# A change to a kernel

A Trainium2 kernel in Tile for eight cores. Each change is traced through the code before it is run; then its result is given, and at the end why.

## The inputs

From the reference program:

~~~python
D_MODEL = 1024
BATCH = 1
SEQ = 512
DEPTH = 2
GRID_W = 64
CTX_LEN = 256
CONV_WIDTH = 512
CONV_K = 31
N_HEADS = 8
QK_DIM = 64
V_DIM = 2 * QK_DIM
ATTN_WIDTH = N_HEADS * V_DIM
QK_COLS = N_HEADS * 2 * QK_DIM
D_FF = 4 * D_MODEL
ROPE_BASE = 10000.0
N_FREQ_AXIS = QK_DIM // 4
Q_BLOCK = 128
EPS = 1e-6
CONV_OFF = 0
Q_OFF = CONV_OFF + 2 * CONV_WIDTH
K_OFF = Q_OFF + QK_COLS
V_OFF = K_OFF + QK_COLS
GATE_OFF = V_OFF + ATTN_WIDTH
IN_COLS = GATE_OFF + 2 * D_MODEL
kernel_name = "hybrid_conformer_diffattn_dit_block"
_drawn_inputs = setup_float32
def setup_float32(seed: int = 0) -> dict:
    key = jax.random.key(0)
    ks = jax.random.split(key, 26)
    f = jnp.float32
    nrm = lambda k, shape, s: (jax.random.normal(k, shape, f) * s).astype(f)
    return {
        "x": nrm(ks[0], (BATCH, SEQ, D_MODEL), 1.0),
        "c": nrm(ks[1], (BATCH, D_MODEL), 1.0),
        "ctx": nrm(ks[2], (BATCH, CTX_LEN, D_MODEL), 1.0),
        "c_ctx": nrm(ks[3], (D_MODEL,), 1.0),
        "w_ada": nrm(ks[4], (DEPTH, D_MODEL, 6 * D_MODEL), 0.5 * D_MODEL ** -0.5),
        "b_ada": nrm(ks[5], (DEPTH, 6 * D_MODEL), 0.02),
        "norm1_g": 1.0 + nrm(ks[6], (DEPTH, D_MODEL), 0.02),
        "w_in": nrm(ks[7], (DEPTH, D_MODEL, IN_COLS), D_MODEL ** -0.5),
        "b_gate": nrm(ks[8], (DEPTH, 2 * D_MODEL), 0.02),
        "q_norm_g": 1.0 + nrm(ks[9], (DEPTH, QK_DIM), 0.02),
        "k_norm_g": 1.0 + nrm(ks[10], (DEPTH, QK_DIM), 0.02),
        "lam_q": nrm(ks[11], (DEPTH, 2, QK_DIM), 0.1),
        "lam_k": nrm(ks[12], (DEPTH, 2, QK_DIM), 0.1),
        "attn_norm_g": 1.0 + nrm(ks[13], (DEPTH, V_DIM), 0.02),
        "w_dw": nrm(ks[14], (DEPTH, CONV_K, CONV_WIDTH), CONV_K ** -0.5),
        "b_dw": nrm(ks[15], (DEPTH, CONV_WIDTH), 0.02),
        "conv_ln_g": 1.0 + nrm(ks[16], (DEPTH, CONV_WIDTH), 0.02),
        "conv_ln_b": nrm(ks[17], (DEPTH, CONV_WIDTH), 0.02),
        "w_conv_out": nrm(ks[18], (DEPTH, CONV_WIDTH, D_MODEL), CONV_WIDTH ** -0.5),
        "w_attn_out": nrm(ks[19], (DEPTH, ATTN_WIDTH, D_MODEL), ATTN_WIDTH ** -0.5),
        "w_out": nrm(ks[20], (DEPTH, D_MODEL, D_MODEL), D_MODEL ** -0.5),
        "norm2_g": 1.0 + nrm(ks[21], (DEPTH, D_MODEL), 0.02),
        "w_mlp1": nrm(ks[22], (DEPTH, D_MODEL, D_FF), D_MODEL ** -0.5),
        "w_mlp2": nrm(ks[23], (DEPTH, D_FF, D_MODEL), D_FF ** -0.5),
    }
def setup_float32(seed=0):
    import zlib
    import numpy as np
    out = dict(_drawn_inputs(seed))
    spreads = {}
    factors = {'norm1_g': 8.0,
     'b_gate': 8.0,
     'q_norm_g': 8.0,
     'k_norm_g': 8.0,
     'lam_q': 6.775,
     'lam_k': 5.47,
     'attn_norm_g': 8.0,
     'b_dw': 8.0,
     'conv_ln_g': 8.0,
     'conv_ln_b': 8.0,
     'norm2_g': 4.277}
    for name, (base, spread) in spreads.items():
        noise = np.random.default_rng([zlib.crc32(name.encode()), seed]).standard_normal(out[name].shape)
        drawn = base * np.exp(spread * noise) if base else spread * noise
        out[name] = __import__('jax').numpy.asarray(drawn.astype(out[name].dtype))
    for name, factor in factors.items():
        out[name] = (out[name] * factor).astype(out[name].dtype)
    return out
def setup_inputs():
    return {k: jnp.asarray(v).astype(jnp.bfloat16) for k, v in setup_float32(0).items()}
~~~

## The kernel

This version passes the check below. Parts that the changes do not touch are left out, as marked.

~~~python
import math
import numpy as np
import concourse.bass as bass
from concourse import mybir
from concourse.masks import make_identity
bf = mybir.dt.bfloat16
f32 = mybir.dt.float32
f32r = mybir.dt.float32r
i32 = mybir.dt.int32
AF = mybir.ActivationFunctionType
ALU = mybir.AluOpType
AX = mybir.AxisListType
GROUPS = [list(range(8))]
EPS = 1e-6
P = 128
MAGIC = float(0x5F3759DF)
def input_shard_spec():
    eight = ("core_a", "core_b", "hbm")
    return {
        "w_mlp1": (None, None, eight),
        "w_mlp2": (None, eight, None),
        "w_out": (None, None, eight),
# ... lines 23 to 30 left out
def _rope_tables():
    inv = 10000.0 ** (-np.arange(16, dtype=np.float64) / 16)
    t = np.arange(512)
    ang = np.concatenate([(t // 64)[:, None] * inv, (t % 64)[:, None] * inv], -1)
    c, s = np.cos(ang), np.sin(ang)
    tab = np.stack([np.concatenate([c, c], -1), np.concatenate([s, -s], -1)], 1)
    return tab.astype(np.float32)
def kernel(tc, ins, outs):
    nc = tc.nc
    pid = nc.partition_id()
    V, A, T, Gp, S = nc.vector, nc.scalar, nc.tensor, nc.gpsimd, nc.sync
    out = outs[0]
    cp = tc.alloc_tile_pool(name="cp", bufs=1)
    wp = tc.alloc_tile_pool(name="wp", bufs=1)
    wk = tc.alloc_tile_pool(name="wk", bufs=2)
    ps = tc.alloc_tile_pool(name="ps", bufs=2, space=bass.MemoryType.PSUM)
    pools = {}
    def big(name="big"):
        return ps.tile([P, 2, 512], f32, name=name, tag="big", bufs=2)
    def mm(shape, dt=f32, name="mm"):
        return ps.tile(shape, dt, name=name, tag="mm", bufs=2)
    def sm(shape, dt=f32, name="sm"):
        return ps.tile(shape, dt, name=name, tag="sm", bufs=2)
    def gather(dst, src, pat, stream, a2a=False):
        with tc.collective(replica_groups=GROUPS, shared_outs=[dst], sems=1, stream=stream) as cc:
            (recv,) = cc.sems
            kw = {"rearrange": pat} if a2a else {"repeat": pat}
            inc = cc.remote_dma_broadcast_einops(dst, src, remote_sem=recv, **kw)
            cc.wait_inc(recv, inc, acquire=[dst])
    def act(o, i, f, **k):
        return A.activation(o, i, f, **k)
    def tt(o, a, b, op, e=None):
        return (e or V).tensor_tensor(out=o, in0=a, in1=b, op=op)
    def ts(o, a, s1, s2, o1, o2, e=None):
        return (e or V).tensor_scalar(o, a, s1, s2, o1, o2)
    def stt(o, a, s, b, o1, o2):
        return V.scalar_tensor_tensor(out=o, in0=a, scalar=s, in1=b, op0=o1, op1=o2)
    def rsqrt(v, shape):
        y = wk.tile(shape, f32, name="nwy", tag="nwy", bufs=4)
        t = wk.tile(shape, f32, name="nwt", tag="nwt", bufs=4)
        ts(y[:].bitcast(i32), v.bitcast(i32), -0.5, MAGIC, ALU.mult, ALU.add)
        for _ in range(2):
            tt(t[:], y[:], y[:], ALU.mult)
            stt(t[:], t[:], -0.5, v, ALU.mult, ALU.mult)
            stt(y[:], t[:], 1.5, y[:], ALU.add, ALU.mult)
        return y
    free = dict(P=0.0, V=0.0, A=0.0, G=0.0, D=0.0)
    ev = {}
    stages = []
    def add(g, off=0.0, chained=True):
        a = next(g, None)
        if a is not None:
            stages.append([g, off, chained, 0.0, a])
    def place(t, ops):
        for o in ops:
            if isinstance(o, list):
                t = max(place(t, [q]) for q in o)
            elif o[0] == "X":
                t += o[1]
            else:
                s = max(t, free[o[0]])
                free[o[0]] = s + o[1]
                t = s + o[1] + 0.12
        return t
    def first(ops):
        return ops[0][0][0] if isinstance(ops[0], list) else ops[0][0]
    def run_all(until):
        while stages and not (until is not None and all(k in ev for k in until)):
            best = None
            for s in stages:
                needs, ops, _ = s[4]
                if any(k not in ev for k in needs):
                    continue
                t = max([s[3]] + [ev[k] for k in needs])
                t = max(t, free.get(first(ops), 0.0))
                if best is None or t + s[1] < best[0]:
                    best = (t + s[1], t, s)
            assert best is not None, [s[4] for s in stages]
            _, t, s = best
            needs, ops, sig = s[4]
            end = place(t, ops)
            print('ATOM', round(t,2), round(end,2), s[0].__name__, s[0].gi_yieldfrom.__name__ if s[0].gi_yieldfrom else '', ops, needs)
            if s[2]:
                s[3] = end
            for k in sig:
                ev[k] = end
            s[4] = next(s[0], None)
            if s[4] is None:
                stages.remove(s)
    rope_t = nc.inline_tensor(_rope_tables(), name="rope_t")
    cr = cp.tile([16, P], bf, name="cr")
    S.dma_start(cr[0:8, :], ins["c"][0].rearrange("(k p) -> k p", p=P))
    S.dma_start(cr[8:16, :], ins["c_ctx"].rearrange("(k p) -> k p", p=P))
    pre = tc.alloc_tile_pool(name="pre", bufs=1)
    wada_in = ins["w_ada"]
    wada_t = wp.tile([P, 8, 4, P], bf, name="wada_p", tag="ada0")
    wada_p = wada_t[:].rearrange("p k j n -> p (k j n)")[:, 0:2048].rearrange("p (k n) -> p k n", n=256)
    S.dma_start(wada_p, wada_in[0, :, bass.ds(pid * 256, 256)].rearrange("(k p) n -> p k n", p=P))
    xt = [pre.tile([P, 2, 1024], bf, name=f"xt{c}") for c in range(3)]
# ... lines 130 to 132 left out
    crn = cp.tile([24, P], bf, name="crn")
    S.dma_start(crn[0:8, :], ins["norm1_g"][0].rearrange("(k p) -> k p", p=P))
    S.dma_start(crn[8:24, :], ins["b_ada"][0, 0:2048].rearrange("(k p) -> k p", p=P))
    ropet = cp.tile([P, 4, 2, 64], f32, name="ropet")
    gb = cp.tile([P, 2, 2, 64], bf, name="gb")
    lqk = cp.tile([P, 2, 4, 64], bf, name="lqk")
# ... lines 139 to 144 left out
    def colsl(t, i, off):
        return t[i, :, bass.ds(pid * P + off, P)].rearrange("(k p) n -> p k n", p=P)
    W = [dict(), dict()]
    def hold(t):
        V.memset(t[0:1], 0.0)
    def alloc(i, nm, shape, pool=None):
        W[i][nm] = (pool or wp).tile(shape, bf, name=f"{nm}{i}", tag=nm if nm != "ada" else f"ada{i}", bufs=2 if nm in ("m1", "m2") else 1)
        return W[i][nm]
    rows = cp.tile([64, P], bf, name="rows")
    BASE = dict(n1=(0, 1), n2=(2, 1), ada=(4, 6), gate=(16, 2), an=(20, 1), bdw=(22, 1), lng=(24, 1), lnb=(26, 1), dw=(28, 15), dwl=(58, 1))
    def col(q, i, j=0):
        return BASE[q][0] + i * BASE[q][1] + j
    def load_rows():
        S.dma_start(rows[0:2, :], ins["norm1_g"][:, bass.ds(pid * P, P)])
        S.dma_start(rows[2:4, :], ins["norm2_g"][:, :])
        S.dma_start(rows[4:16, :], ins["b_ada"].rearrange("i (j d) -> (i j) d", j=6)[:, bass.ds(pid * P, P)])
        S.dma_start(rows[16:20, :], ins["b_gate"].rearrange("i (j d) -> (i j) d", j=2)[:, bass.ds(pid * P, P)])
        S.dma_start(rows[20:22, :], ins["attn_norm_g"][:, :])
        for n, nm in enumerate(("b_dw", "conv_ln_g", "conv_ln_b")):
            S.dma_start(
                rows[22 + 2 * n : 24 + 2 * n, :].rearrange("o (t c) -> o t c", t=2),
                ins[nm][:, :].unsqueeze(1).to_broadcast([2, 2, 64]),
            )
        for i in range(2):
            S.dma_start(
                rows[28 + 15 * i : 43 + 15 * i, :].rearrange("j (t c) -> j t c", t=2),
                ins["w_dw"][i, 0:30, :].rearrange("(j t) c -> j t c", t=2),
            )
        S.dma_start(rows[58:60, 0:64], ins["w_dw"][:, 30, :])
    ordered = tc.manual_schedule(engines={mybir.EngineType.PE, mybir.EngineType.Activation, mybir.EngineType.DVE})
    with ordered:
        ident = cp.tile([P, P], f32, name="ident")
        make_identity(nc, ident[:])
        identb = cp.tile([P, P], bf, name="identb")
        V.tensor_copy(identb[:], ident[:])
        warm = cp.tile([P, 1], f32, name="warm")
        V.memset(warm[:], 0.0)
        act(warm[:], warm[:], AF.Tanh)
        Gp.memset(rows[:], 0.0)
        onesb = cp.tile([P, 1], bf, name="onesb")
        Gp.memset(onesb[:], 1.0)
        mask2 = cp.tile([P, 2], bf, name="mask2")
        Gp.memset(mask2[:], 0.0)
        Gp.memset(mask2[0:64, 0:1], 1.0)
        Gp.memset(mask2[64:128, 1:2], 1.0)
        ones_r = cp.tile([P, P], f32r, name="ones_r")
        Gp.memset(ones_r[:].bitcast(f32), 1.0)
        oneth = cp.tile([P, 2, P], f32r, name="oneth")
# ... lines 193 to 195 left out
        zx = cp.tile([P, 544], bf, name="zx")
        Gp.memset(zx[:], 0.0)
        zc = cp.tile([P, 288], bf, name="zc")
        Gp.memset(zc[:], 0.0)
        i64b = cp.tile([P, 64], bf, name="i64b")
        Gp.tensor_copy(i64b[0:64, :], ident[0:64, 0:64])
        Gp.tensor_copy(i64b[64:128, :], ident[64:128, 64:128])
        cs = cp.tile([P, 8, 4], bf, name="cs")
        mrecv = cp.tile([P, 8, 2, 2], f32, name="mrecv")
        mod0 = cp.tile([P, 16, 2], f32, name="mod0")
        g1f = cp.tile([P, 8, 2], f32, name="g1f")
        def conditioning():
# ... lines 208 to 210 left out
            cT = cp.tile([P, 16], f32, name="cT")
            cth = cp.tile([P, 16], f32, name="cth")
            V.tensor_copy(cT[:], crp[:])
            act(cth[:], cT[:, 0:16], AF.Tanh, scale=0.5)
            ch = cp.tile([P, 16], f32, name="ch")
# ... lines 216 to 225 left out
            msend = cp.tile([P, 2, 2], f32, name="msend")
            mlo = cp.tile([P, 2, 2], f32, name="mlo")
# ... lines 228 to 233 left out
            for j in range(3):
                S.dma_start(tq[:, :, j * P : j * P + P], colsl(ins["w_in"], 0, 1024 + j * 1024))
            for j, nm in enumerate(("wq", "wk", "wv")):
                ev[nm] = free["D"] + 2.0 + 1.46 * (j + 1)
            free["D"] += 4.4
            direct(0, "conv")
            direct(0, "gate")
            load_rows()
            ev["rows"] = free["D"] + 4.0
            for nm in ("xo", "ada", "co", "ao", "wo"):
                direct(0, nm)
# ... lines 245 to 247 left out
            cN = cp.tile([P, 24], f32, name="cN")
# ... lines 249 to 251 left out
        wqr = pre.tile([P, 8, 384], f32r, name="wqr")
        hxr = pre.tile([P, 8, 768], f32r, name="hxr")
        hxb0 = wp.tile([P, 8, 768], bf, name="hxb0", tag="ada1")
        ssx = pre.tile([P, 3, 2], f32, name="ssx")
        dgx = {}
        def xstat(c):
            yield [f"xt{c}"], [[("A", 1.04), ("V", 1.14)]], [f"ss{c}"]
            junk = pre.tile([P, 1024], bf, name="junk", tag="junk", bufs=2)
            act(junk[:], xt[c][:, 0, :], AF.Square, accum_out=ssx[:, c, 0:1])
            junk2 = pre.tile([P, 1024], bf, name="junk2", tag="junk", bufs=2)
            V.scalar_tensor_tensor(out=junk2[:], in0=xt[c][:, 1, :], scalar=1.0, in1=xt[c][:, 1, :], op0=ALU.mult, op1=ALU.mult, accum_out=ssx[:, c, 1:2])
        def xscale(c0, n):
            m = 2 * n
            yield [f"ss{c0 + q}" for q in range(n)], [("V", 2.0 + 0.4 * n)], [f"dgx{c0 + q}" for q in range(n)]
            v = wk.tile([P, m], f32, name="v0", tag="v0")
            ts(v[:], ssx[:, c0 : c0 + n, :].rearrange("p c t -> p (c t)"), 1.0 / 1024, EPS, ALU.mult, ALU.add)
            r = rsqrt(v[:], [P, m])
            rh = wk.tile([P, m], bf, name="rh", tag="rh")
            rl = wk.tile([P, m], f32, name="rlo", tag="rlo")
            V.tensor_copy(rh[:], r[:])
            tt(rl[:], r[:], rh[:], ALU.subtract)
            for q in range(n):
                dgx[c0 + q] = pre.tile([P, 2, 2, P], bf, name=f"dgx{c0 + q}")
                for t in range(2):
                    V.tensor_scalar_mul(dgx[c0 + q][:, t, 0, :], identb[:], r[:, 2 * q + t : 2 * q + t + 1])
                    V.tensor_scalar_mul(dgx[c0 + q][:, t, 1, :], identb[:], rl[:, 2 * q + t : 2 * q + t + 1])
        def xturn(c):
            st = 1 if c == 2 else 0
            for k2 in range(4):
                yield ["mod0", f"dgx{c}"], [("P", 0.55), [("V", 0.45), ("A", 0.45)]], ([f"hx{c}"] if k2 == 3 else [])
                pt = mm([P, 2, 256], name="xp")
                for kk in range(2):
                    for t in range(2):
                        for q in range(2):
                            T.matmul(
                                pt[:, kk, t * P : t * P + P], xt[c][:, t, (2 * k2 + kk) * P : (2 * k2 + kk + 1) * P], dgx[c][:, t, q, :],
                                start=q == 0, stop=q == 1,
                            )
                for kk in range(2):
                    k = 2 * k2 + kk
                    o = hxr[:, k, c * 256 : c * 256 + 256]
                    if kk == 0:
                        V.tensor_scalar(o, pt[:, kk, :], g1f[:, k, st : st + 1], mod0[:, k, st : st + 1], ALU.mult, ALU.add)
                    else:
                        act(o, pt[:, kk, :], AF.Identity, scale=g1f[:, k, st : st + 1], bias=mod0[:, k, st : st + 1])
            yield [], [("G", 1.9)], [f"hxb{c}"]
            Gp.tensor_copy(hxb0[:, :, c * 256 : c * 256 + 256], hxr[:, :, c * 256 : c * 256 + 256].bitcast(f32))
        def convert_w():
            yield ["wq"], [("V", 0.65)], ["cq"]
            V.tensor_copy(wqr[:, :, 0:P], W[0]["qkv"][:, :, 0:P])
            yield ["wk"], [("V", 0.65)], ["ck"]
            V.tensor_copy(wqr[:, :, P : 2 * P], W[0]["qkv"][:, :, P : 2 * P])
            yield ["wv"], [("A", 0.95)], ["cv"]
            act(wqr[:, :, 2 * P : 3 * P], W[0]["qkv"][:, :, 2 * P : 3 * P], AF.Copy)
        lam_init = [0.8 - 0.6 * math.exp(-0.3 * i) for i in range(2)]
        nlam = cp.tile([P, 2], f32, name="nlam")
        pv = cp.tile([P, 64], f32, name="pv")
        def small_tables():
            yield ["rope"], [("G", 0.6), ("V", 0.35), ("A", 0.15), ("V", 0.8)], ["nlam"]
            lprod = wk.tile([P, 4, 64], f32, name="lprod", tag="ya", bufs=1)
            tt(lprod[:], lqk[:, 0], lqk[:, 1], ALU.mult, Gp)
            lsum = cp.tile([P, 4], f32, name="lsum")
            V.tensor_reduce(lsum[:], lprod[:], AX.X, ALU.add)
            act(lsum[:], lsum[:], AF.Exp)
            for i in range(2):
                tt(nlam[:, i : i + 1], lsum[:, 2 * i + 1 : 2 * i + 2], lsum[:, 2 * i : 2 * i + 1], ALU.subtract)
                V.tensor_scalar_add(nlam[:, i : i + 1], nlam[:, i : i + 1], -lam_init[i])
            yield ["rows"], [("P", 0.1), ("V", 0.15)], ["pv"]
            rowp = sm([P, 64], bf, name="rowp")
            T.transpose(rowp[:], rows[:], identb[0:64, 0:64])
            V.tensor_copy(pv[:], rowp[:])
        ctab, stab, gq, diag, attg, hb = [], [], [], [], [], []
        def rope_tables(i):
            yield ["rope"] + (["qk00", "qk01"] if i else []), [("G", 1.0)], (["g4"] if i == 0 else [])
            g4 = cp.tile([P, 2, 2, 64], f32, name=f"g4{i}")
            for c in range(2):
                Gp.tensor_scalar_mul(g4[:, 0, c, :], gb[:, i, 0, :], 0.125)
                Gp.tensor_copy(g4[:, 1, c, :], gb[:, i, 1, :])
            gq.append(g4)
            yield [], [("G", 5.5)], [f"tab{i}"]
            ct = cp.tile([P, 4, 4, 64], f32, name=f"ct{i}", tag="ct")
            sn = cp.tile([P, 4, 4, 64], f32, name=f"sn{i}", tag="sn")
            g4v = g4[:].rearrange("p a c e -> p (a c) e")
            for t in range(4):
                tt(ct[:, t], g4v, ropet[:, t, 0, :].unsqueeze(1).to_broadcast([P, 4, 64]), ALU.mult, Gp)
                tt(sn[:, t], g4v, ropet[:, t, 1, :].unsqueeze(1).to_broadcast([P, 4, 64]), ALU.mult, Gp)
            ctab.append(ct)
            stab.append(sn)
        def conv_tables(i):
            yield ["pv"], [("V", 0.4), [("V", 1.2), ("G", 3.3)]], [f"dg{i}"]
            hbt = cp.tile([P, 18], f32, name=f"hbt{i}")
            V.tensor_scalar_mul(hbt[:, 0:1], pv[:, col("lng", i) : col("lng", i) + 1], 0.5)
            V.tensor_scalar_mul(hbt[:, 1:2], pv[:, col("lnb", i) : col("lnb", i) + 1], 0.5)
            V.tensor_scalar_mul(hbt[:, 2:17], pv[:, col("dw", i) : col("dw", i) + 15], 0.5)
            V.tensor_scalar_mul(hbt[:, 17:18], pv[:, col("dwl", i) : col("dwl", i) + 1], 0.5)
            ag_ = cp.tile([P, 3], f32, name=f"attg{i}")
            V.tensor_scalar_mul(ag_[:, 0:1], pv[:, col("an", i) : col("an", i) + 1], 1.0 - lam_init[i])
            V.tensor_scalar_mul(ag_[:, 1:3], pv[:, col("gate", i) : col("gate", i) + 2], 0.5)
            dg = cp.tile([P, 16, 64], bf, name=f"dg{i}", tag="dg")
            for j in range(16):
                (V if j % 2 else Gp).tensor_scalar_mul(dg[:, j, :], i64b[:], hbt[:, 2 + j : 3 + j])
            diag.append(dg)
            attg.append(ag_)
            hb.append(hbt)
        modo = [cp.tile([P, 6, 2], f32, name=f"modo{i}") for i in range(2)]
        gxh = [cp.tile([P, 2], f32, name=f"gxh{i}") for i in range(2)]
        g2p = [cp.tile([P, 2], f32, name=f"g2p{i}") for i in range(2)]
        g1p = cp.tile([P, 2], f32, name="g1p")
        def own_mods(i, j0):
            for j in range(j0, 6, 2):
                yield [f"ada{i}{j + 1}", "pv"], [("P", 0.8), ("V", 0.4)], ([f"mods{i}"] if j == 4 else [])
                po = sm([P, 2, 4], name="po")
                for jj in range(2):
                    for k in range(8):
                        T.matmul(po[:, jj, :], W[i]["ada"][:, k, j + jj - j0, :], cs[:, k, :], start=k == 0, stop=k == 7)
                lo = wk.tile([P, 2, 2], f32, name="mlo2", tag="mlo2", bufs=2)
                tt(lo[:], po[:, :, 2:4], pv[:, col("ada", i, j) : col("ada", i, j) + 2].unsqueeze(2).to_broadcast([P, 2, 2]), ALU.add)
                tt(modo[i][:, j : j + 2, :], po[:, :, 0:2], lo[:], ALU.add)
            V.tensor_scalar_mul(gxh[i][:], modo[i][:, 2, :], 0.5)
            ts(g2p[i][:], modo[i][:, 4, :], 1.0, pv[:, col("n2", i) : col("n2", i) + 1], ALU.add, ALU.mult)
            if i == 1:
                ts(g1p[:], modo[i][:, 1, :], 1.0, pv[:, col("n1", i) : col("n1", i) + 1], ALU.add, ALU.mult)
        xown = cp.tile([P, 768], f32, name="xown0")
        xo = pre.tile([P, 6, P], bf, name="xo")
        xcur = {c: xown[:, c * 256 : c * 256 + 256] for c in range(3)}
        def own_x():
            yield ["xo"], [("P", 0.5), ("A", 0.8)], ["xown"]
            xop = mm([P, 768], bf, name="xop")
            for t in range(6):
                T.transpose(xop[:, t * P : t * P + P], xo[:, t, :], identb[:])
            act(xown[:], xop[:], AF.Copy)
# ... lines 383 to 409 left out
        def make(i, nm):
            shape, cost, f = parts(i, nm)
            t = None if shape is None else alloc(i, nm, shape, pools["mid"] if nm in ("m1", "m2") else None)
            return f(t)
        def direct(i, nm):
            cost = parts(i, nm)[1]
            for dst, src, key in make(i, nm):
                S.dma_start(dst, src)
                free["D"] += cost
                ev[key] = free["D"] + 2.0
        def paced(i, nm, need):
            cost = parts(i, nm)[1]
            yield need, [("D", cost), ("X", 2.0)], ["_ld"]
            ld = make(i, nm)
            for k, (dst, src, key) in enumerate(ld):
# ... lines 425 to 431 left out
                if k == len(ld) - 1 or nm == "ada":
                    ev[key] = free["D"] + 2.0
        def gtile(c, name):
            return pools["mid"].tile([P, 8, 256], bf, name=name, tag=f"gt{c}", bufs=2)
        SEND = [("X", 0.75), ("D", 1.46), ("X", 0.35)]
        TINY = [("X", 0.6), ("D", 0.03), ("X", 0.6)]
        def qkv(i, c, hx, w):
            need = ["cq", "ck", "cv", f"hx{c}", "tab0"] if i == 0 else ["qkvw1", f"hg1{c}", "tab1", "v0_5"]
            if c == 2 and i == 0:
                need = need[:-1] + ["g4"]
            yield need, [("P", 3.2), ("A", 0.48), ("V", 1.9 if c < 2 else 1.3), ("V", 1.5), ("V", 0.7)], []
            pq = big()
            w = w or W[i]["qkv"]
            for t in range(2):
                for k in range(8):
                    T.matmul(pq[:, t, 0:384], hx(k, t), w[:, k, :], start=k == 0, stop=k == 7)
            sq = wk.tile([P, 2, 256], f32, name="sq", tag="sq", bufs=1)
            act(sq[:], pq[:, :, 0:256], AF.Square)
            act(vt[:, 2 * c : 2 * c + 2, :], pq[:, :, 256:384], AF.Copy)
            qa = wk.tile([P, 2, 256], f32, name="qa", tag="qa", bufs=2)
            if c < 2:
                qb = wk.tile([P, 2, 256], f32, name="qb", tag="qb", bufs=1)
                ct = ctab[i][:, 2 * c : 2 * c + 2].rearrange("p t a e -> p t (a e)")
                sn = stab[i][:, 2 * c : 2 * c + 2].rearrange("p t a (h e) -> p t a h e", h=2)
                tt(qa[:], pq[:, :, 0:256], ct, ALU.mult)
                pv4 = pq[:, :, 0:256].rearrange("p t (a h e) -> p t a h e", h=2, e=32)
                qb4 = qb[:].rearrange("p t (a h e) -> p t a h e", h=2, e=32)
                for h in range(2):
                    tt(qb4[:, :, :, h, :], pv4[:, :, :, 1 - h, :], sn[:, :, :, 1 - h, :], ALU.mult)
                tt(qa[:], qa[:], qb[:], ALU.add, Gp)
            else:
                tt(qa[:], pq[:, :, 0:256], gq[i][:].rearrange("p a c e -> p (a c e)").unsqueeze(1).to_broadcast([P, 2, 256]), ALU.mult)
            ssq = wk.tile([P, 2, 4], f32, name="ssq", tag="ssq")
            V.tensor_reduce(ssq[:], sq[:].rearrange("p t (a e) -> p t a e", e=64), AX.X, ALU.add)
            v = wk.tile([P, 8], f32, name="vq", tag="vq")
            ts(v[:], ssq[:].rearrange("p t a -> p (t a)"), 1.0 / 64, EPS, ALU.mult, ALU.add)
            r = rsqrt(v[:], [P, 8])
            tt(
                qa[:].rearrange("p t (a e) -> p (t a) e", e=64),
                qa[:].rearrange("p t (a e) -> p (t a) e", e=64),
                r[:].unsqueeze(2).to_broadcast([P, 8, 64]), ALU.mult,
            )
            yield [], [("P", 1.0), ("A", 0.55)], [f"qk{i}{c}"]
            pt = mm([P, 2, 256], name="qkp")
            for t in range(2):
                for a in range(2):
                    T.transpose(pt[:, a, t * P : t * P + P], qa[:, t, a * P : a * P + P], ident[:])
            act(qT[:, c * 256 : c * 256 + 256], pt[:, 0, :], AF.Copy)
            act(kT[:, c * 256 : c * 256 + 256], pt[:, 1, :], AF.Copy)
        def attend(i, chunks, done):
            units = [(c, t) for c in chunks for t in range(2)]
            st = [dict() for _ in units]
            chs = {}
            key = lambda s, n: f"{s}{i}_{n}"
            def scores(n, cc):
                c, t = units[n]
# ... lines 488 to 491 left out
                sp = ps.tile([P, 1024], f32, name="sp", tag="big", bufs=2)
# ... lines 493 to 499 left out
            def soft(n, cc):
# ... lines 501 to 505 left out
                if cc == 0:
                    d["s2"] = wk.tile([P, 2], f32, name="s2", tag="s2", bufs=3)
                    d["nm"] = wk.tile([P, 2], f32, name="nm", tag="nm", bufs=3)
# ... lines 509 to 511 left out
                e = wk.tile([P, 768], bf, name=f"e{cc}", tag=f"e{cc}")
                act(e[:, 0 : nk * P], sp[:, 0 : nk * P], AF.Exp, bias=nm[:, cc : cc + 1], accum_out=d["s2"][:, cc : cc + 1])
                d["E"].append(e)
            def weight(n):
# ... lines 516 to 519 left out
                if t == 0:
                    chs[c] = dict(
                        rsv=wk.tile([P, 2], f32, name="rsv", tag="rsv"),
                        ssa=wk.tile([P, 2], f32, name="ssa", tag="ssa"),
                        osb=wk.tile([P, 2, P], f32, name="osb", tag="osb"),
                    )
                s2 = d["s2"]
                rs = wk.tile([P, 2], f32, name="rs", tag="rs", bufs=3)
                V.reciprocal(rs[:], s2[:])
                rat = wk.tile([P, 1], f32, name="rat", tag="rat", bufs=3)
                stt(rat[:], s2[:, 0:1], rs[:, 1:2], nlam[:, i : i + 1], ALU.mult, ALU.mult)
                w = wk.tile([P, 768], bf, name="w", tag="w")
# ... lines 532 to 534 left out
            def turn(n):
                c, t = units[n]
                d = st[n]
                nk = 6 if c < 2 else 2
                yield [key("w", n)], [("P", 0.07 * nk), ("A", 0.2 + 0.35 * nk / 6)], [key("t", n)]
                wtp = mm([P, 768], bf, name="wtp")
                for k in range(nk):
                    T.transpose(wtp[:, k * P : k * P + P], d["w"][:, k * P : k * P + P], identb[:])
                wt = wk.tile([P, 768], bf, name="wt", tag="wt")
                act(wt[:, 0 : nk * P], wtp[:, 0 : nk * P], AF.Copy)
                d["wt"] = wt
            def value(n):
                c, t = units[n]
                d = st[n]
                lo, nk = (0, 6) if c < 2 else (4, 2)
                yield [key("t", n)], [("P", 0.07 * nk), ("A", 0.55)], [key("v", n)]
                po = sm([P, P], name="po_att")
                for k in range(nk):
                    T.matmul(po[:], d["wt"][:, k * P : k * P + P], vt[:, lo + k, :], start=k == 0, stop=k == nk - 1)
                h = chs[c]
                act(h["osb"][:, t, :], po[:], AF.Copy, scale=h["rsv"][:, t : t + 1])
                junk = wk.tile([P, P], f32, name="junka", tag="junka", bufs=1)
                act(junk[:], po[:], AF.Square, scale=h["rsv"][:, t : t + 1], accum_out=h["ssa"][:, t : t + 1])
            def finish(c, n):
                yield [key("v", n)], [("V", 1.5), ("V", 0.4)], [key("f", n)]
                h = chs[c]
                v = wk.tile([P, 2], f32, name="va", tag="va")
                ts(v[:], h["ssa"][:], 1.0 / 128, EPS, ALU.mult, ALU.add)
                r = rsqrt(v[:], [P, 2])
                on = wk.tile([P, 2, P], bf, name="on", tag="on")
                for t in range(2):
                    V.tensor_scalar_mul(on[:, t, :], h["osb"][:, t, :], r[:, t : t + 1])
                h["on"] = on
            def ship(c, n):
                yield [key("f", n)], [("P", 0.15), ("A", 0.3)] + SEND, [f"ag{i}{c}"]
                op = mm([P, 256], bf, name="op")
                for t in range(2):
                    T.transpose(op[:, t * P : t * P + P], chs[c]["on"][:, t, :], identb[:])
                dst = wk.tile([P, 256], bf, name="atT", tag="atT", bufs=2)
                act(dst[:], op[:], AF.Copy, scale=attg[i][:, 0:1])
                ag = gtile(c, "ag")
                gather(ag[:], dst[:], "R p f -> S p R f", c)
                done[c] = ag
            N = len(units)
# ... lines 579 to 607 left out
        def conv_in(i, s0, n, hx, zp, off, need, key):
            yield need, [("P", 1.05 * n / 256), ("A", 0.2 + 0.2 * n / 256), ("V", 0.6 * n / 256)], [key]
            pc = mm([P, 512], name="pc")
            for k in range(8):
                T.matmul(pc[:, 0:n], W[i]["conv"][:, k, :], hx(k, s0, n), start=k == 0, stop=k == 7)
            th = wk.tile([64, 512], bf, name="cth_", tag="cth_", bufs=1)
            act(th[:, 0:n], pc[64:128, 0:n], AF.Tanh, scale=0.5)
            stt(zp[0:64, 16 + off : 16 + off + n], th[:, 0:n], 1.0, pc[0:64, 0:n], ALU.add, ALU.mult)
            V.tensor_copy(zp[64:128, 15 + off : 15 + off + n], zp[0:64, 16 + off : 16 + off + n])
        def conv_taps(i, zp, n, o, res, need, key):
# ... lines 618 to 626 left out
            zb = wk.tile([P, 2, 256], bf, name="zb", tag="zb")
# ... lines 628 to 631 left out
        def conv_norm(i, streams, need):
# ... lines 633 to 646 left out
            snd = wk.tile([P, 2 * nt], f32, name="snd", tag=f"snd{i}", bufs=1)
            V.tensor_copy(snd[:], pst[:, 0 : 2 * nt])
            rcv = wk.tile([P, 8, 2 * nt], f32, name="rcv", tag=f"rcv{i}", bufs=1)
            gather(rcv[:], snd[:], "R p f -> S p R f", "z")
            yield [], [("V", 2.6)], []
            tot = wk.tile([P, nt, 2], f32, name="tot", tag=f"tot{i}", bufs=1)
            V.tensor_reduce(tot[:].rearrange("p t q -> p (t q)"), rcv[:].rearrange("p r f -> p f r"), AX.X, ALU.add)
            V.tensor_scalar_mul(tot[:], tot[:], 1.0 / 512)
            msq = wk.tile([P, nt], f32, name="msq", tag=f"msq{i}", bufs=1)
            tt(msq[:], tot[:, :, 0], tot[:, :, 0], ALU.mult)
            v = wk.tile([P, nt], f32, name="vz", tag=f"vz{i}", bufs=1)
            stt(v[:], tot[:, :, 1], EPS, msq[:], ALU.add, ALU.subtract)
            r = rsqrt(v[:], [P, nt])
            rn = wk.tile([P, nt, 2], f32, name="rn", tag=f"rn{i}", bufs=1)
            V.tensor_copy(rn[:, :, 0], r[:])
            stt(rn[:, :, 1], tot[:, :, 0], -1.0, r[:], ALU.mult, ALU.mult)
            for n, (o, tb) in enumerate(blocks):
                yield [], [("G", 1.3)], [f"dgr{i}{n}"]
                dgr = wk.tile([P, 2, 2, P], f32r, name="dgr", tag="dgr", bufs=2)
# ... lines 666 to 677 left out
                th = wk.tile([P, P], f32, name="lth", tag="lth", bufs=1)
                u = wk.tile([P, P], f32, name="lu", tag="lu", bufs=1)
# ... lines 680 to 684 left out
            zg = pools["mid"].tile([P, 8, zw], bf, name="zg", tag="zg", bufs=1)
            gather(zg[:], zn[:, 0:zw], "R p f -> S p R f", "z")
            pools["zg"] = zg
        def gates(i, s0, n, hx, need, key):
            for j in range(2):
                yield need + [f"gate{i}", f"dg{i}"], [("P", 1.05 * n / 256), ("A", 0.2 + 0.2 * n / 256)], [key + str(j)]
                pg = mm([P, 512], name="pg")
                for k in range(8):
                    T.matmul(pg[:, 0:n], W[i]["gate"][:, k, j * P : j * P + P], hx(k, s0, n), start=k == 0, stop=k == 7)
                act(ga[:, j, s0 : s0 + n], pg[:, 0:n], AF.Tanh, scale=0.5, bias=attg[i][:, 1 + j : 2 + j])
        def yconv(i, o, n, h, s0, need, key):
            yield need + [f"zg{i}", f"co{i}"], [("P", 1.05 * n / 256), ("V", 0.35)], [key]
            zg = pools["zg"]
            py = mm([P, 256], name="py")
            rw = slice(h * 64, h * 64 + 64)
            for r in range(8):
                T.matmul(py[:, 0:n], W[i]["co"][rw, r, :], zg[rw, r, o : o + n], start=r == 0, stop=r == 7)
            stt(yc[:, s0 : s0 + n], ga[:, 0, s0 : s0 + n], 1.0, py[:, 0:n], ALU.add, ALU.mult)
        def stats_send(c, x):
            yield [], [("A", 0.35), ("P", 0.1), ("V", 0.1)] + TINY, []
            sq = wk.tile([P, 256], bf, name="nsq", tag="nsq", bufs=1)
            act(sq[:], x, AF.Square)
            pn = sm([P, 2], name="pn")
            for t in range(2):
                T.matmul(pn[:, t : t + 1], sq[:, t * P : t * P + P], onesb[:], start=True, stop=True)
            sn = wk.tile([P, 2], f32, name="sns", tag=f"sns{c}", bufs=2)
            V.tensor_copy(sn[:], pn[:])
            rc = wk.tile([P, 8, 2], f32, name="rc", tag=f"rc{c}", bufs=2)
            gather(rc[:], sn[:], "R p f -> S p R f", c)
            pools[f"rc{c}"] = rc
        def norm_send(c, x, gcol, scol, name, key):
            yield [], [("V", 2.2)], []
            rc = pools[f"rc{c}"]
            tot = wk.tile([P, 2], f32, name="ntot", tag="ntot")
            V.tensor_reduce(tot[:], rc[:].rearrange("p r f -> p f r"), AX.X, ALU.add)
            v = wk.tile([P, 2], f32, name="nv", tag="nv")
            ts(v[:], tot[:], 1.0 / 1024, EPS, ALU.mult, ALU.add)
            r = rsqrt(v[:], [P, 2])
            dg = wk.tile([P, 2, P], f32r, name="ndg", tag=f"ndg{c}", bufs=1)
            for t in range(2):
                V.tensor_scalar_mul(dg[:, t, :], ident[:], r[:, t : t + 1])
            yield [], [("P", 0.2), ("V", 0.7)] + SEND, [key]
            pb = mm([P, 256], name="npb")
            T.matmul(pb[:], ones_r[:], dg[:].rearrange("p t e -> p (t e)"), start=True, stop=True)
            h = wk.tile([P, 256], f32, name="nh", tag="nh", bufs=1)
            tt(h[:], x, pb[:], ALU.mult)
            hb_ = wk.tile([P, 256], bf, name="nhb", tag="nhb", bufs=2)
            ts(hb_[:], h[:], gcol, scol, ALU.mult, ALU.add)
            hg = gtile(c, name)
            gather(hg[:], hb_[:], "R p f -> S p R f", c)
            pools[f"hg{c}"] = hg
        def chain(i, c, ags):
# ... lines 737 to 743 left out
            ya = wk.tile([P, 256], f32, name="ya", tag="ya", bufs=1)
            stt(ya[:], ga[:, 1, c * 256 : c * 256 + 256], 1.0, py[:], ALU.add, ALU.mult)
            m = wk.tile([P, 256], bf, name="m", tag="m", bufs=2)
# ... lines 747 to 753 left out
            xn = wk.tile([P, 256], f32, name="xa", tag=f"xa{c}", bufs=1)
# ... lines 755 to 758 left out
            at = wk.tile([P, 4, 256], bf, name="at", tag=f"at{c}", bufs=1)
            for f2 in range(2):
# ... lines 761 to 767 left out
                rl = wk.tile([P, 2, 256], f32, name="rl", tag="rl", bufs=2)
# ... lines 769 to 775 left out
            for d4 in range(2):
                yield [f"m2{i}"], [("P", 2.1), [("A", 0.5), ("V", 0.6)]] + ([] if d4 == 0 else SEND), [f"pr{i}{c}{d4}"]
                if part is None:
                    part = pools["mid"].tile([P, 8, 256], bf, name="part", tag=f"part{min(c, 1)}", bufs=1)
# ... lines 780 to 796 left out
            xb = wk.tile([P, 256], f32, name="xb", tag=f"xb{c}", bufs=1)
# ... lines 798 to 805 left out
            else:
# ... lines 807 to 810 left out
                fo = wk.tile([P, 2, P], bf, name="fo", tag="on")
                V.tensor_copy(fo[:], pf[:])
                fg = pools["mid"].tile([P, 2, 8, P], bf, name="fg", tag=f"gt{c}", bufs=2)
                gather(fg[:], fo[:], "R p t c -> S p t R c", c)
                S.dma_start(out[0, c * 256 : c * 256 + 256, :].rearrange("(t p) d -> p t d", p=P), fg[:].rearrange("p t r c -> p t (r c)"))
        qT = cp.tile([P, 768], f32r, name="qT")
        kT = cp.tile([P, 768], f32r, name="kT")
        vt = cp.tile([P, 6, P], bf, name="vt")
        z1 = cp.tile([P, 384], f32, name="z1")
        zn = cp.tile([P, 384], bf, name="zn")
        ga = cp.tile([P, 2, 768], bf, name="ga")
        yc = cp.tile([P, 768], f32, name="yc")
        hx0 = lambda k, s0, n: hxb0[:, k, s0 : s0 + n]
        hx1 = lambda k, s0, n: hxg[s0 // 256][:, k, :]
        hxg = {}
# ... lines 826 to 836 left out
        for c in (2, 0, 1):
            add(qkv(0, c, lambda k, t, c=c: hxr[:, k, c * 256 + t * P : c * 256 + t * P + P], wqr), 0.3)
# ... lines 839 to 842 left out
        pools["mid"] = tc.alloc_tile_pool(name="mid", bufs=1, reuse_waits="tile")
# ... lines 844 to 852 left out
        add(own_mods(0, 2), 1.5)
        def alias(need, keys):
            yield need, [("X", 0.0)], keys
        for c, o, n, h, s0, ab in ((0, 0, 256, 0, 0, "ab"), (1, 0, 256, 1, 256, "ab"), (2, 256, 128, 0, 512, "a"), (2, 256, 128, 1, 640, "b")):
# ... lines 857 to 866 left out
        def loads1():
            for nm, need in (
                ("qkv", ["m20", "cq", "ck", "cv"]), ("conv", ["ci0x", "ci0c"]), ("ada", ["g0x1", "g0c1", "ci0x", "ci0c"]), ("gate", ["g0x1", "g0c1"]),
                ("m1", []), ("m2", []), ("co", ["yc00a", "yc01a", "yc02a", "yc02b"]), ("ao", ["mg00", "mg01", "mg02"]), ("wo", ["wout00", "wout01", "wout02"]),
            ):
                yield from paced(1, nm, need)
        add(loads1(), 0.3)
        def rope1():
            yield ["tp0x"], [("X", 0.0)], []
            yield from rope_tables(1)
        add(rope1(), 0.5)
        def late():
            yield ["tp0x", "tp0c", "zg0"], [("X", 0.0)], []
            yield from conv_tables(1)
            yield from own_mods(1, 0)
        add(late(), 0.5)
        ags1, zbs1 = {}, []
        for c in (0, 1, 2):
            add(qkv(1, c, lambda k, t, c=c: hxg[c][:, k, t * P : t * P + P], None), 0.2)
        for c in (0, 1):
            add(conv_in(1, c * 256, 256, hx1, zx, c * 256, ["conv1", f"hg1{c}", "tp0x"], f"ci1{c}"), 0.5)
            add(gates(1, c * 256, 256, hx1, [f"hg1{c}", "yc00a", "yc01a", f"mg0{c}"], f"ga1{c}"), 1.0)
        add(conv_taps(1, zx, 256, 0, zbs1, ["ci10", "ci11"], "tp1"), 0.5)
        add(conv_norm(1, zbs1, ["tp1"]), 0.2)
# ... lines 891 to 900 left out
~~~

## The check

Each version is built for the chip and then run in the instruction-level simulator with its race detector on. The run must end, and the outputs must be finite and agree with the reference within bounds. A version can fail by a data race, a semaphore race, a deadlock, NaN or inf, wrong values, a read of memory that it has not written, or a refusal by the build. The simulator fills memory that was never written with NaN and refuses most reads of bytes that still belong to an earlier tile. Tile gives a tile its slot at its first write; tiles of one tag take their slots in the order in which the code first writes them, while other ready work may be reordered; a deadlock over slots is found when the kernel is built.

## Change 1, to the kernel above

~~~diff
--- before.py
+++ after.py
@@ -50,7 +50,7 @@
     def mm(shape, dt=f32, name="mm"):
         return ps.tile(shape, dt, name=name, tag="mm", bufs=2)
     def sm(shape, dt=f32, name="sm"):
-        return ps.tile(shape, dt, name=name, tag="sm", bufs=2)
+        return ps.tile(shape, dt, name=name, tag="sm", bufs=1)
     def gather(dst, src, pat, stream, a2a=False):
         with tc.collective(replica_groups=GROUPS, shared_outs=[dst], sems=1, stream=stream) as cc:
             (recv,) = cc.sems
@@ -77,21 +77,28 @@
     free = dict(P=0.0, V=0.0, A=0.0, G=0.0, D=0.0)
     ev = {}
     stages = []
+    warming = []
+    wz = cp.tile([P, 512], bf, name="wz")
+    def keep_warm(n):
+        d = ps.tile([P, 512], f32, name="dum", tag="dum", bufs=1)
+        for _ in range(n):
+            T.matmul(d[:], wz[:, 0:P], wz[:], start=True, stop=True)
     def add(g, off=0.0, chained=True):
         a = next(g, None)
         if a is not None:
             stages.append([g, off, chained, 0.0, a])
-    def place(t, ops):
+    def place(t, ops, fr):
         for o in ops:
             if isinstance(o, list):
-                t = max(place(t, [q]) for q in o)
+                t = max(place(t, [q], fr) for q in o)
             elif o[0] == "X":
                 t += o[1]
             else:
-                s = max(t, free[o[0]])
-                free[o[0]] = s + o[1]
+                s = max(t, fr[o[0]])
+                fr[o[0]] = s + o[1]
                 t = s + o[1] + 0.12
         return t
+    idle = dict.fromkeys(free, 0.0)
     def first(ops):
         return ops[0][0][0] if isinstance(ops[0], list) else ops[0][0]
     def run_all(until):
@@ -102,14 +109,16 @@
                 if any(k not in ev for k in needs):
                     continue
                 t = max([s[3]] + [ev[k] for k in needs])
-                t = max(t, free.get(first(ops), 0.0))
-                if best is None or t + s[1] < best[0]:
-                    best = (t + s[1], t, s)
+                score = place(t, ops, dict(free)) - place(0.0, ops, dict(idle)) + s[1]
+                if best is None or score < best[0]:
+                    best = (score, t, s)
             assert best is not None, [s[4] for s in stages]
             _, t, s = best
             needs, ops, sig = s[4]
-            end = place(t, ops)
-            print('ATOM', round(t,2), round(end,2), s[0].__name__, s[0].gi_yieldfrom.__name__ if s[0].gi_yieldfrom else '', ops, needs)
+            gap = t - free["P"]
+            if gap > 0.5 and first(ops) == "P" and warming:
+                keep_warm(min(12, int(gap * 0.65 / 0.27)))
+            end = place(t, ops, free)
             if s[2]:
                 s[3] = end
             for k in sig:
@@ -180,6 +189,7 @@
         warm = cp.tile([P, 1], f32, name="warm")
         V.memset(warm[:], 0.0)
         act(warm[:], warm[:], AF.Tanh)
+        V.memset(wz[:], 0.0)
         Gp.memset(rows[:], 0.0)
         onesb = cp.tile([P, 1], bf, name="onesb")
         Gp.memset(onesb[:], 1.0)
@@ -236,6 +246,8 @@
             for j, nm in enumerate(("wq", "wk", "wv")):
                 ev[nm] = free["D"] + 2.0 + 1.46 * (j + 1)
             free["D"] += 4.4
+            warming.append(True)
+            keep_warm(14)
             direct(0, "conv")
             direct(0, "gate")
             load_rows()
@@ -278,7 +290,7 @@
         def xturn(c):
             st = 1 if c == 2 else 0
             for k2 in range(4):
-                yield ["mod0", f"dgx{c}"], [("P", 0.55), [("V", 0.45), ("A", 0.45)]], ([f"hx{c}"] if k2 == 3 else [])
+                yield ["mod0", f"dgx{c}"], [("P", 1.1), [("V", 0.35), ("A", 0.6)]], ([f"hx{c}"] if k2 == 3 else [])
                 pt = mm([P, 2, 256], name="xp")
                 for kk in range(2):
                     for t in range(2):
@@ -290,7 +302,7 @@
                 for kk in range(2):
                     k = 2 * k2 + kk
                     o = hxr[:, k, c * 256 : c * 256 + 256]
-                    if kk == 0:
+                    if k % 3 == 0:
                         V.tensor_scalar(o, pt[:, kk, :], g1f[:, k, st : st + 1], mod0[:, k, st : st + 1], ALU.mult, ALU.add)
                     else:
                         act(o, pt[:, kk, :], AF.Identity, scale=g1f[:, k, st : st + 1], bias=mod0[:, k, st : st + 1])
@@ -435,49 +447,52 @@
             return pools["mid"].tile([P, 8, 256], bf, name=name, tag=f"gt{c}", bufs=2)
         SEND = [("X", 0.75), ("D", 1.46), ("X", 0.35)]
         TINY = [("X", 0.6), ("D", 0.03), ("X", 0.6)]
-        def qkv(i, c, hx, w):
-            need = ["cq", "ck", "cv", f"hx{c}", "tab0"] if i == 0 else ["qkvw1", f"hg1{c}", "tab1", "v0_5"]
-            if c == 2 and i == 0:
-                need = need[:-1] + ["g4"]
-            yield need, [("P", 3.2), ("A", 0.48), ("V", 1.9 if c < 2 else 1.3), ("V", 1.5), ("V", 0.7)], []
-            pq = big()
-            w = w or W[i]["qkv"]
-            for t in range(2):
-                for k in range(8):
-                    T.matmul(pq[:, t, 0:384], hx(k, t), w[:, k, :], start=k == 0, stop=k == 7)
-            sq = wk.tile([P, 2, 256], f32, name="sq", tag="sq", bufs=1)
-            act(sq[:], pq[:, :, 0:256], AF.Square)
-            act(vt[:, 2 * c : 2 * c + 2, :], pq[:, :, 256:384], AF.Copy)
-            qa = wk.tile([P, 2, 256], f32, name="qa", tag="qa", bufs=2)
-            if c < 2:
-                qb = wk.tile([P, 2, 256], f32, name="qb", tag="qb", bufs=1)
-                ct = ctab[i][:, 2 * c : 2 * c + 2].rearrange("p t a e -> p t (a e)")
-                sn = stab[i][:, 2 * c : 2 * c + 2].rearrange("p t a (h e) -> p t a h e", h=2)
-                tt(qa[:], pq[:, :, 0:256], ct, ALU.mult)
-                pv4 = pq[:, :, 0:256].rearrange("p t (a h e) -> p t a h e", h=2, e=32)
-                qb4 = qb[:].rearrange("p t (a h e) -> p t a h e", h=2, e=32)
-                for h in range(2):
-                    tt(qb4[:, :, :, h, :], pv4[:, :, :, 1 - h, :], sn[:, :, :, 1 - h, :], ALU.mult)
-                tt(qa[:], qa[:], qb[:], ALU.add, Gp)
-            else:
-                tt(qa[:], pq[:, :, 0:256], gq[i][:].rearrange("p a c e -> p (a c e)").unsqueeze(1).to_broadcast([P, 2, 256]), ALU.mult)
-            ssq = wk.tile([P, 2, 4], f32, name="ssq", tag="ssq")
-            V.tensor_reduce(ssq[:], sq[:].rearrange("p t (a e) -> p t a e", e=64), AX.X, ALU.add)
-            v = wk.tile([P, 8], f32, name="vq", tag="vq")
-            ts(v[:], ssq[:].rearrange("p t a -> p (t a)"), 1.0 / 64, EPS, ALU.mult, ALU.add)
-            r = rsqrt(v[:], [P, 8])
-            tt(
-                qa[:].rearrange("p t (a e) -> p (t a) e", e=64),
-                qa[:].rearrange("p t (a e) -> p (t a) e", e=64),
-                r[:].unsqueeze(2).to_broadcast([P, 8, 64]), ALU.mult,
-            )
-            yield [], [("P", 1.0), ("A", 0.55)], [f"qk{i}{c}"]
-            pt = mm([P, 2, 256], name="qkp")
-            for t in range(2):
-                for a in range(2):
-                    T.transpose(pt[:, a, t * P : t * P + P], qa[:, t, a * P : a * P + P], ident[:])
-            act(qT[:, c * 256 : c * 256 + 256], pt[:, 0, :], AF.Copy)
-            act(kT[:, c * 256 : c * 256 + 256], pt[:, 1, :], AF.Copy)
+        def qkv(i, cs_, hx, w):
+            n = len(cs_)
+            ssq = wk.tile([P, n, 2, 4], f32, name="ssq", tag=f"ssq{n}")
+            qas = {}
+            for m, c in enumerate(cs_):
+                need = ["cq", "ck", "cv", f"hx{c}", "tab0"] if i == 0 else ["qkvw1", f"hg1{c}", "tab1", "v0_5"]
+                if c == 2 and i == 0:
+                    need = need[:-1] + ["g4"]
+                yield need, [("P", 3.2), ("A", 0.48), ("V", 1.9 if c < 2 else 1.3)], []
+                pq = big()
+                wt_ = w or W[i]["qkv"]
+                for t in range(2):
+                    for k in range(8):
+                        T.matmul(pq[:, t, 0:384], hx(c, k, t), wt_[:, k, :], start=k == 0, stop=k == 7)
+                sq = wk.tile([P, 2, 256], f32, name="sq", tag="sq", bufs=1)
+                act(sq[:], pq[:, :, 0:256], AF.Square)
+                qa = qas[c] = wk.tile([P, 2, 256], f32, name="qa", tag=("qa0", "qa1", "rl")[c], bufs=(1, 1, 2)[c])
+                if c < 2:
+                    qb = wk.tile([P, 2, 256], f32, name="qb", tag="qb", bufs=1)
+                    ct = ctab[i][:, 2 * c : 2 * c + 2].rearrange("p t a e -> p t (a e)")
+                    sn = stab[i][:, 2 * c : 2 * c + 2].rearrange("p t a (h e) -> p t a h e", h=2)
+                    tt(qa[:], pq[:, :, 0:256], ct, ALU.mult)
+                    pv4 = pq[:, :, 0:256].rearrange("p t (a h e) -> p t a h e", h=2, e=32)
+                    qb4 = qb[:].rearrange("p t (a h e) -> p t a h e", h=2, e=32)
+                    for h in range(2):
+                        tt(qb4[:, :, :, h, :], pv4[:, :, :, 1 - h, :], sn[:, :, :, 1 - h, :], ALU.mult)
+                    tt(qa[:], qa[:], qb[:], ALU.add, Gp)
+                else:
+                    tt(qa[:], pq[:, :, 0:256], gq[i][:].rearrange("p a c e -> p (a c e)").unsqueeze(1).to_broadcast([P, 2, 256]), ALU.mult)
+                V.tensor_reduce(ssq[:, m], sq[:].rearrange("p t (a e) -> p t a e", e=64), AX.X, ALU.add)
+                act(vt[:, 2 * c : 2 * c + 2, :], pq[:, :, 256:384], AF.Copy)
+            yield [], [("V", 1.7), ("V", 0.7 * n)], []
+            v = wk.tile([P, 8 * n], f32, name="vq", tag=f"vq{n}")
+            ts(v[:], ssq[:].rearrange("p n t a -> p (n t a)"), 1.0 / 64, EPS, ALU.mult, ALU.add)
+            r = rsqrt(v[:], [P, 8 * n])
+            for m, c in enumerate(cs_):
+                q4 = qas[c][:].rearrange("p t (a e) -> p (t a) e", e=64)
+                tt(q4, q4, r[:, 8 * m : 8 * m + 8].unsqueeze(2).to_broadcast([P, 8, 64]), ALU.mult)
+            for m, c in enumerate(cs_):
+                yield [], [("P", 1.0), ("A", 0.55)], [f"qk{i}{c}"]
+                pt = mm([P, 2, 256], name="qkp")
+                for t in range(2):
+                    for a in range(2):
+                        T.transpose(pt[:, a, t * P : t * P + P], qas[c][:, t, a * P : a * P + P], ident[:])
+                act(qT[:, c * 256 : c * 256 + 256], pt[:, 0, :], AF.Copy)
+                act(kT[:, c * 256 : c * 256 + 256], pt[:, 1, :], AF.Copy)
         def attend(i, chunks, done):
             units = [(c, t) for c in chunks for t in range(2)]
             st = [dict() for _ in units]
@@ -553,7 +568,7 @@
                     T.matmul(po[:], d["wt"][:, k * P : k * P + P], vt[:, lo + k, :], start=k == 0, stop=k == nk - 1)
                 h = chs[c]
                 act(h["osb"][:, t, :], po[:], AF.Copy, scale=h["rsv"][:, t : t + 1])
-                junk = wk.tile([P, P], f32, name="junka", tag="junka", bufs=1)
+                junk = wk.tile([P, P], f32, name="junka", tag="lth", bufs=1)
                 act(junk[:], po[:], AF.Square, scale=h["rsv"][:, t : t + 1], accum_out=h["ssa"][:, t : t + 1])
             def finish(c, n):
                 yield [key("v", n)], [("V", 1.5), ("V", 0.4)], [key("f", n)]
@@ -726,7 +741,7 @@
             yield [], [("P", 0.2), ("V", 0.7)] + SEND, [key]
             pb = mm([P, 256], name="npb")
             T.matmul(pb[:], ones_r[:], dg[:].rearrange("p t e -> p (t e)"), start=True, stop=True)
-            h = wk.tile([P, 256], f32, name="nh", tag="nh", bufs=1)
+            h = wk.tile([P, 256], f32, name="nh", tag="ya", bufs=1)
             tt(h[:], x, pb[:], ALU.mult)
             hb_ = wk.tile([P, 256], bf, name="nhb", tag="nhb", bufs=2)
             ts(hb_[:], h[:], gcol, scol, ALU.mult, ALU.add)
@@ -834,8 +849,8 @@
         add(convert_w())
         add(rope_tables(0), -1.0)
         add(small_tables())
-        for c in (2, 0, 1):
-            add(qkv(0, c, lambda k, t, c=c: hxr[:, k, c * 256 + t * P : c * 256 + t * P + P], wqr), 0.3)
+        for c in ((2,), (0, 1)):
+            add(qkv(0, c, lambda c, k, t: hxr[:, k, c * 256 + t * P : c * 256 + t * P + P], wqr), 0.3)
         add(own_x(), 2.0)
         add(conv_tables(0), 1.0)
         run_all({"qk00", "qk01", "qk02", "xown", "hxb0", "hxb1", "hxb2"})
@@ -881,8 +896,8 @@
             yield from own_mods(1, 0)
         add(late(), 0.5)
         ags1, zbs1 = {}, []
-        for c in (0, 1, 2):
-            add(qkv(1, c, lambda k, t, c=c: hxg[c][:, k, t * P : t * P + P], None), 0.2)
+        for c in ((0, 1), (2,)):
+            add(qkv(1, c, lambda c, k, t: hxg[c][:, k, t * P : t * P + P], None), 0.2)
         for c in (0, 1):
             add(conv_in(1, c * 256, 256, hx1, zx, c * 256, ["conv1", f"hg1{c}", "tp0x"], f"ci1{c}"), 0.5)
             add(gates(1, c * 256, 256, hx1, [f"hg1{c}", "yc00a", "yc01a", f"mg0{c}"], f"ga1{c}"), 1.0)
~~~

### Trace

1. The hunks, in the diff's order.
- `sm`: tag "sm" goes from two slots to one.
- New `wz` [P, 512] bf in `cp`. `keep_warm` adds PSUM tag "dum", one slot. `place` takes the clock table as an argument.
- `run_all` uses a new score, which changes issue order, and may call `keep_warm`.
- `V.memset(wz[:], 0.0)` is added; `conditioning` appends to `warming` and calls `keep_warm(14)`.
- `xturn`: the V/A split goes by `k % 3`.
- `qkv` takes a tuple of chunks. Tags become ssq{n}, vq{n}, qa0, qa1 and, for c = 2, "rl".
- "junka" moves to tag "lth", "nh" moves to "ya".
- The `add(qkv(...))` calls are grouped, and their lambdas take (c, k, t).

2. PSUM space. `big` is [P, 2, 512] f32, 4096 bytes, two slots: 4 banks. `sp` has the same size and tag. `mm` at its largest is [P, 512] f32, 2048 bytes, two slots: 2 banks. "sm" is now 1 bank. "dum" is 512 × 4 = 2048 bytes: 1 bank. The sum is 4 + 2 + 1 + 1 = 8, exactly the eight banks that the Trainium skill's PSUM page gives. The space fits.

3. SBUF space, in bytes per partition. `wz` adds 1024. "junka" gives back 512 and "nh" 1024. "qa" was 2 × 2048; qa0 and qa1 are 2048 each, so no growth. ssq was 2 × 32; now ssq1 is 2 × 32 and ssq2 2 × 64: +128. vq grows likewise: +128. nwy and nwt grow from [P, 8] to [P, 16] with four slots each: 2 × 4 × 32 = +256. Net: 1024 − 1536 + 512 = 0. "lth" is [P, P] f32 in both users; "ya" is 1024 bytes in all its users. No growth.

4. The warming matmuls. Are the operands written? `V.memset(wz[:], 0.0)` stands in the ordered block after the warm activation, ahead of `conditioning`. Stationary is `wz[:, 0:P]` (128 × 128), moving is 128 × 512, both bf16 in SBUF; the output is one bank of fp32, legal for TensorE. Every matmul has start and stop set, so nothing accumulates on stale bits. Nobody reads `d`. Two dum tiles in one slot are written only by PE, and matmuls complete in program order by the Trainium skill's TensorE page. Zeros make no NaN. Could a dum `start` clear another group's bits? Its bank is its own, so no.

5. One slot for "sm". A deadlock would need a tile whose reader waits, directly or through other queued work, on a later sm tile's first write. `rowp`: transpose, then `V.tensor_copy(pv[:], rowp[:])` in the same atom. `po` in `own_mods`: 16 matmuls, then two V reads in the same atom; j = 0, 2, 4 repeat this. `po_att`: matmuls, then two activations, same atom. `pn`: two matmuls, then `V.tensor_copy(sn[:], pn[:])`. Each reader is queued before the next sm write, and none waits on later PE work. The `pst` lines in `conv_norm` and the allocations in `conditioning` are left out and stay open.

6. `run_all`. For `alias`, ops is `[("X", 0.0)]`: score = t + off. For `qkv` ops, `place(0.0, ops, dict(idle))` works on a copy, as does `dict(free)`, so only the chosen stage changes the real clocks. `first(ops)` handles the nested list. The selection loop still skips stages with unmet `needs`, so keys still gate issue. Order changes only among ready stages. Does that break a Python-side handover? `yconv` takes `pools["zg"]` when it runs, and layer 1 replaces it in `conv_norm(1)`. That stage needs tp1, hence ci10 and ci11, hence hg10 and hg11. The keys for chunk 2, yc02a and yc02b, do not lie visibly on that path, but their stages are ready once zg0, co0 and the gate key exist, long before; layer 1 `co` loading also names them. Starvation that long would need a very bad score, and the score tracks start delay plus a small offset.

7. `qkv` for (0, 1). `add` runs to the first yield, creating ssq [P, 2, 2, 4] without a write, so no slot yet. m = 0, c = 0: pq matmuls, `sq`, qa0, then `ssq[:, 0]`, [P, 2, 4]. m = 1, c = 1: qa1, `ssq[:, 1]`. Both halves are written before `ssq[:].rearrange("p n t a -> p (n t a)")`, 16 columns. `v` is 8 × 2 = 16, as is r. Slices are r[:, 0:8] and r[:, 8:16], ordered (t a), as `q4` orders its middle axis. For (2,): n = 1, 8 columns. `hx(c, k, t)` matches both new lambdas. Values are unchanged.

8. The vt copy now comes after the reduce in the text, but in the same atom; pq keeps its slot until that reader. Layer 1 overwriting qT, kT and vt is still held by "v0_5" in each chunk's `need`. In the first phase `until` names qk00, qk01 and qk02, and hxb0, hxb1 and hxb2, so every read of `hxr` and `wqr` is issued before the phase ends.

9. Long-lived tiles at low slot counts. qa0 and qa1 have one slot each, with one tile per layer; layer 0's transposes are issued before layer 1 begins. Chunk 2's qa holds one of two "rl" slots across yields, and in layer 1 a `chain` of layer 0 may issue its own rl tiles in between. Does PE or DVE then wait for a transpose queued behind? One rl slot remains, and slots come from a free pool. If each rl tile is written and consumed inside its f2 pass, the remaining slot is enough. The consuming lines in `chain` are left out; the risk remains but no printed line makes it a cycle.

10. Shared single-slot tags. "ya": `lprod` is read at once by the reduce; `nh` is written by `tt` and read by the next `ts`; `ya` in `chain` is written before `m`. "lth": `junk` has no reader; `th` in `conv_norm` has its uses in unseen lines. No printed tile here spans a yield, so each later writer waits only on earlier work.

11. `xturn`: k = 0, 3, 6 go to V, the other five to A. Every k of 0 to 7 is written exactly once, with the same scale and bias. V and A share the pt bank, and the tracked same-bank accesses of one tile are serialised.

12. Weighing. Both memories balance, indices agree, and new operands have writers. The riskiest new access is chunk 2's qa on tag "rl" while `chain` uses that tag, closed by `bufs=(1, 1, 2)[c]` leaving a second slot. Next is the single sm slot, closed in the printed users by same-atom reads. The forecast is a pass, with a build-time slot deadlock as the main alternative.

Verdict before the run: it passes the check (chance of passing: 79 in 100).

### Result

The version passed the check.

## Why change 1 passed

A near version deadlocked:

~~~text
concourse.bass_interp.DeadlockException: Deadlock detected!
Tile ct1_845 (needed by I-847, InstTensorTensor from kernel.py::63) is waiting for a slot of tag 'ct' of pool 'cp' (bufs=1); all of that tag's slots are held by ct0_351.
Tile sn1_846 (needed by I-848, InstTensorTensor from kernel.py::63) is waiting for a slot of tag 'sn' of pool 'cp' (bufs=1); all of that tag's slots are held by sn0_352.
Tile qa_591 (needed by I-593, InstTensorTensor from kernel.py::63) is waiting for a slot of tag 'qa0' of pool 'wk' (bufs=1); all of that tag's slots are held by qa_568.
If the tiles on a line above must be live at the same time, raise bufs= for their tag or give some of them another tag.
[cut]
~~~

From that version to this one:

~~~diff
--- before.py
+++ after.py
@@ -464,5 +464,5 @@
                 sq = wk.tile([P, 2, 256], f32, name="sq", tag="sq", bufs=1)
                 act(sq[:], pq[:, :, 0:256], AF.Square)
-                qa = qas[c] = wk.tile([P, 2, 256], f32, name="qa", tag=f"qa{c % 2}", bufs=1)
+                qa = qas[c] = wk.tile([P, 2, 256], f32, name="qa", tag=("qa0", "qa1", "rl")[c], bufs=(1, 1, 2)[c])
                 if c < 2:
                     qb = wk.tile([P, 2, 256], f32, name="qb", tag="qb", bufs=1)
~~~

The place most easily broken is the life of `qa` in the regrouped `qkv`. It is written in its chunk's atom, rescaled by a later atom and read by `T.transpose` in a third. PE, Activation and DVE follow the written order, and `run_all` may place another stage's atom between them. A shared single slot is therefore safe only if the holder's last read is not queued behind the next tile's first write.

In the near version `tag=f"qa{c % 2}"` gave chunks 0 and 2 the same one-slot tag `qa0`. In layer 0 they belong to separate stages, `(2,)` and `(0, 1)`. The message shows `qa_591` waiting while `qa_568` holds `qa0`, likely chunk 0 and chunk 2. The blocked write sits on DVE, and the older tile's rescale or transpose likely stands behind it. The waits of `ct1` and `sn1` on `ct0` and `sn0` are likely consequences, since chunks 0 and 1 still have to read those tables.

`tag=("qa0", "qa1", "rl")[c], bufs=(1, 1, 2)[c]` gives each chunk its own tag: `qa0` and `qa1` see one tile per layer, and chunk 2 shares only the two-slot `rl`. The old kernel had two `qa` slots and rescaled within the first atom. The rule comes from the code and the message.

On a chip. No chip run of this version is shown, and a pass in the simulator leaves that open.

The trace in hindsight. The forecast was right. Step 9 decided it: `qa0` and `qa1` have "one tile per layer", and layer 0's transposes are issued before layer 1, because `until` waits for qk00, qk01 and qk02. It spent its doubt on `rl` against `chain` and did not set out the chunk 0 and chunk 2 conflict that the tag choice avoids. Steps 5, 9 and 10 leave unseen lines of `conditioning`, `conv_norm` and `chain` open, and step 6 partly guesses about starvation. The pass settles, for this built order, the slot doubts on `sm`, `rl` and `lth` and the handover of `pools["zg"]`.

To carry over. When an ordered stage is regrouped so that a tile lives across several yields, list every chunk mapped to its tag, and check that no other stage's first write can be queued before the holder's last read when the slots are full.
